# A change to a kernel

A Trainium2 kernel in raw Bass. Each change is traced through the code before it is run; then its result is given, and at the end why.

## The inputs

From the reference program:

~~~python
D_MODEL = 1024
BATCH = 1
SEQ = 1024
DEPTH = 2
DEC_BATCH = 1
DEC_SEQ = 32
PAST_LEN = 1024
CHUNK = 64
QBLOCK = 128
D_MIX = D_MODEL
M_HEADS = 8
M_DK = 64
M_DV = 64
M_WIDTH = M_HEADS * M_DV
A_HEADS = 8
NOPE_DIM = 64
ROPE_DIM = 32
V_DIM = 64
A_WIDTH = A_HEADS * V_DIM
Q_RANK = 256
KV_RANK = 256
ROPE_THETA = 10000.0
D_FF = -(-8 * D_MODEL // (3 * 256)) * 256
RMS_EPS = 1e-6
F_BIAS_INIT = 3.0
ATTN_SCALE = (NOPE_DIM + ROPE_DIM) ** -0.5
IN_SIZES = (M_HEADS * M_DK, M_HEADS * M_DK, M_WIDTH, M_WIDTH, 2 * M_HEADS, Q_RANK, KV_RANK, ROPE_DIM)
D_IN = 2 * M_HEADS * M_DK + 2 * M_WIDTH + 2 * M_HEADS + Q_RANK + KV_RANK + ROPE_DIM
kernel_name = "hymba_mlstm_mla_streaming_step"
_drawn_inputs = setup_inputs
def setup_inputs(seed: int = 0) -> dict:
    key = jax.random.key(seed)
    ks = jax.random.split(key, 24)
    f32 = jnp.float32
    def nrm(k, shape, scale):
        return jax.random.normal(k, shape, f32) * scale
    def gain(k, shape):
        return 1.0 + 0.05 * jax.random.normal(k, shape, f32)
    b_gates = jnp.concatenate([nrm(ks[8], (DEPTH, M_HEADS), 0.1),
                               F_BIAS_INIT + nrm(ks[9], (DEPTH, M_HEADS), 0.5)], axis=-1)
    return {
        "x_prompt": nrm(ks[0], (BATCH, SEQ, D_MODEL), 1.0),
        "x_sample": nrm(ks[1], (DEC_BATCH, DEC_SEQ, D_MODEL), 1.0),
        "cache_ckv": nrm(ks[2], (DEPTH, DEC_BATCH, PAST_LEN, KV_RANK), 1.0),
        "cache_krope": nrm(ks[3], (DEPTH, DEC_BATCH, PAST_LEN, ROPE_DIM), 1.0),
        "state_mlstm_C": nrm(ks[4], (DEPTH, DEC_BATCH, M_HEADS, M_DK, M_DV), 0.5),
        "state_mlstm_n": nrm(ks[5], (DEPTH, DEC_BATCH, M_HEADS, M_DK), 0.5),
        "state_mlstm_m": nrm(ks[6], (DEPTH, DEC_BATCH, M_HEADS), 1.0),
        "g_pre_mix": gain(ks[10], (DEPTH, D_MODEL)),
        "g_post_mix": gain(ks[11], (DEPTH, D_MODEL)),
        "g_pre_ffn": gain(ks[12], (DEPTH, D_MODEL)),
        "g_post_ffn": gain(ks[13], (DEPTH, D_MODEL)),
        "w_in": nrm(ks[7], (DEPTH, D_MODEL, D_IN), D_MODEL ** -0.5),
        "b_gates": b_gates,
        "g_mlstm_head": gain(ks[14], (DEPTH, M_WIDTH)),
        "g_q_norm": gain(ks[15], (DEPTH, Q_RANK)),
        "w_uq": nrm(ks[16], (DEPTH, Q_RANK, A_HEADS * (NOPE_DIM + ROPE_DIM)), Q_RANK ** -0.5),
        "g_kv_norm": gain(ks[17], (DEPTH, KV_RANK)),
        "w_ukv": nrm(ks[18], (DEPTH, KV_RANK, A_HEADS * (NOPE_DIM + V_DIM)), KV_RANK ** -0.5),
        "w_out": nrm(ks[19], (DEPTH, D_MIX, D_MODEL), D_MIX ** -0.5),
        "w_ffn_in": nrm(ks[20], (DEPTH, D_MODEL, 2 * D_FF), D_MODEL ** -0.5),
        "w_ffn_out": nrm(ks[21], (DEPTH, D_FF, D_MODEL), D_FF ** -0.5),
    }
def setup_inputs(seed=0):
    import zlib
    import numpy as np
    out = dict(_drawn_inputs(seed))
    spreads = {}
    factors = {'g_q_norm': 4.183}
    for name, (base, spread) in spreads.items():
        noise = np.random.default_rng([zlib.crc32(name.encode()), seed]).standard_normal(out[name].shape)
        drawn = base * np.exp(spread * noise) if base else spread * noise
        out[name] = jnp.asarray(drawn.astype(out[name].dtype))
    for name, factor in factors.items():
        out[name] = (out[name] * factor).astype(out[name].dtype)
    return out
~~~

## The kernel

This version passes the check below. Parts that the changes do not touch are left out, as marked.

~~~python
from contextlib import ExitStack
import concourse.bass as bass
from concourse import mybir
F32 = mybir.dt.float32
F32R = mybir.dt.float32r
ALU = mybir.AluOpType
ACT = mybir.ActivationFunctionType
AX = mybir.AxisListType.X
P = 128
D = 1024
KT = D // P
SEQ, DEC, PAST = 1024, 32, 1024
T = SEQ + DEC
NG = 3
TG = T // NG
LAYERS = 2
HEADS, HD = 8, 64
PAIRS = HEADS // 2
ROPE = 32
RANK = 256
# ... lines 21 to 26 left out
KEYS = T + PAST
HB = HD + 1
SLAB = 1024
BANK = 512
# ... lines 31 to 41 left out
SET_PAIRS, SET_OUT, SET_FFN = 1, (21, 0), (25, 4)
SET_USES = (91, 70)
TILES = 161
TILE_PAIRS, TILE_LATENT, TILE_OUT, TILE_FFN = 1, 17, 21, 29
NORMS = 6
# ... lines 47 to 51 left out
BLOCKS = [(_kt, _kt * P, 512) for _kt in range(4)] + [(_kt, max(512, _kt * P), SEQ) for _kt in range(8)]
# ... lines 53 to 55 left out
def encoder_step(nc, a, o):
    with ExitStack() as ctx:
        base = -(-nc.sbuf_base // 32) * 32
        room = (nc.sbuf_usable_end - base) // 32 * 32
        ctx.enter_context(nc.sbuf_tensor("arena", [P, room // 4], F32))
        place = [0]
        def home(name, col, cols, dt=F32, rows=P):
            return nc.alloc_sbuf_tensor_at(name, [rows, cols], dt, offset=base + 4 * col)
# ... lines 64 to 68 left out
        def sem(name):
            return ctx.enter_context(nc.semaphore(name))
        X = sb("residual", KT * T)
        Y = sb("branch", KT * T)
        STAGE = place[0]
# ... lines 74 to 77 left out
        W2 = sb("work", 2 * T)
        SS = sb("sum_squares", T)
        RS = sb("rstd", T)
        N4COL = place[0]
        N4 = sb("gates_by_token", CH * 32)
        UCOL = place[0]
        UROW = sb("b_minus_m", TP, rows=8)
        TRIG = home("trig", UCOL, T)[64:128, :]
        IDN = sb("identity", P)
        ONES = sb("ones", P)
# ... lines 88 to 96 left out
        SMALL = sb("small", 64)
# ... lines 98 to 100 left out
        PS = ctx.enter_context(nc.psum_tensor("acc", [P, 8 * BANK], F32))
        x_spill = nc.dram_tensor("x_spill", [P, KT * T], F32, kind="Internal").ap()
        def bank(b, w, rows=(0, P), off=0):
            return PS[rows[0]:rows[1], b * BANK + off:b * BANK + off + w]
        def pset(s, rows=(0, P)):
            return PS[rows[0]:rows[1], 3 * s * BANK:3 * (s + 1) * BANK].rearrange("p (n c) -> p n c", n=3)[:, :, 0:TG]
        def by(ap, n):
            return ap.rearrange("p (n c) -> p n c", n=n)
# ... lines 109 to 112 left out
        def xt(k):
            return X[:, k * T:(k + 1) * T]
        def yt(k):
            return Y[:, k * T:(k + 1) * T]
        QT, KTT, VT, OM = X[:, 0:TP], X[:, TP:2 * TP], X[:, 2 * TP:3 * TP], X[:, 3 * TP:3 * TP + T]
        KW = X[:, 4 * TP:5 * TP]
        VX = X[:, 5 * TP:5 * TP + CH * 2 * HB]
        C0 = 5 * TP + CH * 2 * HB
        CS = X[:, C0:C0 + 11 * 2 * HB]
        def cs(c, rows=(0, P), cols=(0, 2 * HB)):
            return X[rows[0]:rows[1], C0 + c * 2 * HB + cols[0]:C0 + c * 2 * HB + cols[1]]
        def gt(i, c0=0, c1=TP):
            return Y[0:8, i * TP + c0:i * TP + c1]
        G4 = 5 * TP
        QTS = (QT, Y[:, 4 * T:4 * T + TP])
        KTS = (KTT, Y[:, 4 * T + TP:4 * T + 2 * TP])
# ... lines 129 to 136 stand in the diff
        CQH, CQL = home("cq_hi", STAGE, 2 * T, F32R), home("cq_lo", STAGE + 2 * T, 2 * T, F32R)
        CKH, CKL = home("ckv_hi", STAGE + 4 * T, 2 * T, F32R), home("ckv_lo", STAGE + 6 * T, 2 * T, F32R)
        HEAD0, HEAD1 = STAGE + 8 * T, STAGE + 8 * T + 4 * SEQ
        QH = [home(f"q_hi{i}", c, SEQ, F32R) for i, c in enumerate((HEAD0, HEAD1))]
        QL = [home(f"q_lo{i}", c + SEQ, SEQ, F32R) for i, c in enumerate((HEAD0, HEAD1))]
        KH = [home(f"k_hi{i}", c + 2 * SEQ, SEQ, F32R) for i, c in enumerate((HEAD0, HEAD1))]
# ... lines 143 to 152 stand in the diff
        PTT = Y[:, 4 * T:4 * T + 2048]
        QS, PT9 = home("sample_q", N4COL, 256), home("sample_p_new", N4COL, 256)
        KRF = Y[64:96, 6 * T:6 * T + KEYS]
        KRRAW = 7 * T
        VN = X[:, 0:8 * 768]
        QF = X[0:96, 6144:6144 + SEQ]
        KF = X[0:64, 7168:7168 + SEQ], W2[0:64, T:T + SEQ]
        WUKT = W2[0:64, 0:2048]
        PR = [SS[:, 0:BANK], SS[:, BANK:2 * BANK], RS[:, 0:BANK], RS[:, BANK:2 * BANK]]
# ... lines 162 to 164 left out
        raw_free = [sem("raw_free0"), sem("raw_free1")]
        slab_ready = [sem(f"slab_ready{i}") for i in range(3)]
        slab_free = [sem(f"slab_free{i}") for i in range(3)]
        tile_done = sem("tile_done")
        emptied = [sem("set_emptied0"), sem("set_emptied1")]
# ... lines 170 to 176 stand in the diff
        gate_exps, gate_turned, gates_ready = sem("gate_exps"), sem("gate_turned"), sem("gates_ready")
        m_stored = sem("m_stored")
        mixer_cleared = sem("mixer_cleared")
        state_loaded, state_stored, states_ready = sem("state_loaded"), sem("state_stored"), sem("states_ready")
        chain_done, vx_tail, kv_turned, vx_ready, kw_ready, upd_ready = sem("chain_done"), sem("vx_tail"), sem("kv_turned"), sem("vx_ready"), sem("kw_ready"), sem("upd_ready")
        u_split, u_ready, pt_ready = sem("u_split"), sem("u_ready"), sem("pt_ready")
# ... lines 183 to 185 left out
        cache_loaded, rows_known = sem("cache_loaded"), sem("rows_known")
        lat_scaled, lat_hi, lat_ready = sem("lat_scaled"), sem("lat_hi"), sem("lat_ready")
        cache_turned, cache_taken, new_taken = sem("cache_turned"), sem("cache_taken"), sem("new_taken")
        kr_mul, kr_turned, kr_full = sem("kr_mul"), sem("kr_turned"), sem("kr_full")
# ... lines 190 to 213 left out
        def _(sp):
# ... lines 215 to 225 left out
            for l in range(LAYERS):
                one = bass.ds(l, 1)
                sp.wait_ge(raw_free[0], l * RAW_USES[0] + 1)
                g = RAW[:, 0:SLAB].rearrange("p (k c) -> p k c", k=KT)
                for dst, src, n in ((0, COL_G, 8), (32, COL_G + 8, 8), (64, COL_KR, 32), (96, COL_KR + 16, 16), (112, COL_KR, 16)):
                    sp.dma_start(g[:, :, dst:dst + n], w_in[one, :, :, src:src + n].rearrange("l p k c -> (l p) k c")).then_inc(gate_raw_landed, 16)
# ... lines 232 to 246 left out
                for p in range(PAIRS - 1):
                    for i in range(3):
                        pair_slab(p + 1, i)
                    sp.wait_ge(chain_done, l * PAIRS + p + 1)
# ... lines 251 to 254 left out
                sp.wait_ge(chain_done, (l + 1) * PAIRS)
                latent_slab(3)
                store_states(PAIRS - 1)
                for k in range(2):
                    sp.wait_ge(raw_free[k], l * RAW_USES[k] + RAW_UQ[k] + 1)
                    hs = RAW[:, k * SLAB:(k + 1) * SLAB].rearrange("p (h c) -> p h c", h=HEADS)
                    for dst, src, n in ((0, 0, 96), (96, 80, 16), (112, 64, 16)):
                        sp.dma_start(hs[:, :, dst:dst + n], w_uq[one, :, k, :, src:src + n].rearrange("l p h c -> (l p) h c")).then_inc(uq_landed[k], 16)
# ... lines 263 to 287 left out
        def _(pool):
# ... lines 289 to 291 left out
            def split(l, slot, use, landed, count, to=None, to_use=None):
# ... lines 293 to 297 left out
                pool.tensor_tensor(hi, raw, ONES[:, 0:1].broadcast_to([P, SLAB]), ALU.mult)
# ... lines 299 to 305 left out
                    pool.wait_ge(hi_ready, (l * 2 + i) * KT + k + 1)
                    pool.tensor_tensor(HL[:, k * T:(k + 1) * T], yt(k), HH[:, k * T:(k + 1) * T], ALU.subtract).then_inc(h_ready_pool, 1)
            with pool.Fori(0, LAYERS) as l:
                split(l, 0, 0, gate_raw_landed, (l + 1) * 16 * 5)
                before_norm(l, 0)
# ... lines 311 to 324 stand in the diff
                    for e in range(2):
                        raw = RAW[:, k * SLAB:(k + 1) * SLAB].rearrange("p (h s c) -> p s h c", s=2, h=HEADS)[:, e]
                        hi, lo = wide(WKH[:, k * SLAB:(k + 1) * SLAB])[:, e], wide(WKL[:, k * SLAB:(k + 1) * SLAB])[:, e]
                        pool.tensor_tensor(hi, raw, ONES[:, 0:1].unsqueeze(2).broadcast_to([P, HEADS, HD]), ALU.mult)
                        pool.drain()
# ... lines 330 to 332 left out
                places = IDN[96:112, 96:104].unsqueeze(2).broadcast_to([16, 8, 64])
                column = lambda c: RC[96:112, c:c + 1].unsqueeze(2).broadcast_to([16, 8, 64])
                def constant_rows(i):
                    pool.tensor_tensor(chunk(KH[i], 0), column(0), column(0), ALU.mult)
                    pool.tensor_tensor(chunk(KH[i], 1), places, column(0), ALU.add)
# ... lines 338 to 340 left out
                    pool.tensor_tensor(chunk(QH[i], 0), places, column(1), ALU.mult)
                    pool.tensor_tensor(chunk(QH[i], 1), column(2), column(2), ALU.mult)
# ... lines 343 to 346 left out
                    pool.tensor_tensor(KL[i][64:96], KRF[:, 0:SEQ], KH[i][64:96], ALU.subtract)
# ... lines 348 to 360 left out
                pool.wait_ge(lat_ready, l * 4 + 4)
                pool.wait_ge(new_taken, l + 1)
                one32 = ONES[:, 0:1].unsqueeze(2).broadcast_to([P, 32, HD])
                pool.tensor_tensor(VN.rearrange("p (j c) -> p j c", c=192)[:, :, 64:128], one32, one32, ALU.mult).then_inc(v_ones, 1)
# ... lines 365 to 386 left out
        def _(pe):
# ... lines 388 to 393 left out
            def wait_set(l, s, use):
                pe.wait_ge(emptied[s], l * SET_USES[s] + use + 1)
# ... lines 396 to 423 left out
            def mean_square(l, i, summed, count, total=SS):
                pe.wait_ge(summed, count)
                for n in range(NG):
                    mm = pe.matmul(bank(n, TG), ONES[:, :], total[:, n * TG:(n + 1) * TG], start=True, stop=True)
                mm.then_inc(ms_ready, 1)
            def sum_squares(l, i):
                for k in range(KT):
# ... lines 431 to 434 left out
                    mm.then_inc(sq_added if k < KT - 1 else ms_ready, 1)
# ... lines 436 to 446 left out
            with pe.Fori(0, LAYERS) as l:
                sum_squares(l, 0)
                mm = product(l, 0, 0, 0, 0, ready=h_tile(l, 0))
                mm.then_inc(tile_done, 1)
                pe.drain().then_inc(slab_free[0], 1)
                def fill(p, a, b):
                    for t in range(a, b):
# ... lines 454 to 456 left out
                        if k == KT - 1:
                            mm.then_inc(tile_done, 1)
                def mlstm(p, par):
# ... lines 460 to 467 left out
                    pe.transpose(bank(7, P, off=P), KTS[par][:, last], IDN[:, :]).then_inc(kv_turned, 1)
# ... lines 469 to 487 left out
                    pe.wait_ge(u_split, l + 1)
                    pe.wait_ge(states_ready, u + 1)
                    u_rows(0)
                    for g in range(3):
# ... lines 492 to 519 left out
                        for c in range(CG):
                            mm = pe.transpose(bank(6, P, off=c * P), HBUF[:, c * P:(c + 1) * P], IDN[:, :])
# ... lines 522 to 526 left out
                for c in range(CH):
                    mm = pe.transpose(PS[:, 3 * BANK + c * P:3 * BANK + (c + 1) * P], X[:, G4 + c * P:G4 + (c + 1) * P], IDN[:, :])
                for j in range(PAIRS):
                    mm = pe.matmul(bank(6, CH, off=j * CH), SEL[:, j * P:(j + 1) * P], SMALL[0:8, 40:40 + CH], start=True, stop=True)
                mm.then_inc(gate_turned, 1)
                fill(0, 2 * KT, 4 * KT)
                pe.drain().then_inc(slab_free[1], 1)
                pe.wait_ge(gates_ready, l + 1)
                mlstm(0, 0)
                mlstm(1, 1)
# ... lines 537 to 552 stand in the diff
                    h, k = j // 2, j % 2
                    out, src = PS[0:64, 3 * BANK + j * P:3 * BANK + (j + 1) * P], RAW[:, k * SLAB + h * P:k * SLAB + h * P + 64]
                    if j == 0:
                        pe.matmul(out, src, IDN[:, :], start=True, stop=True)
# ... lines 557 to 566 stand in the diff
                            w, x = slice(k * SLAB + h * P, k * SLAB + (h + 1) * P), slice(k * T + n * BANK, k * T + (n + 1) * BANK)
                            mm = three(bank(n, BANK), SH[:, w], SL[:, w], CQH[:, x], CQL[:, x], k == 0, k == 1)
                    mm.then_inc(q_proj, 1)
                    if h == HEADS - 1:
                        pe.drain().then_inc(slab_free[0], 1)
                        pe.drain().then_inc(slab_free[1], 1)
                def k_pair(p):
                    for n in range(2):
                        for k in range(2):
                            w, x = slice(k * SLAB + p * P, k * SLAB + (p + 1) * P), slice(k * T + n * BANK, k * T + (n + 1) * BANK)
                            mm = three(bank(n, BANK), WKH[:, w], WKL[:, w], CKH[:, x], CKL[:, x], k == 0, k == 1)
# ... lines 578 to 580 left out
                    for j in range(j0, j1):
                        i, k0, k1 = MAX_BLOCKS[j]
                        if j >= len(banks):
                            pe.wait_ge(smax_taken, hd * NM + j - len(banks) + 1)
                        pe.matmul(bank(banks[j % len(banks)], k1 - k0), QH[i2][0:MROWS, i * P:(i + 1) * P], KH[i2][0:MROWS, k0:k1], start=True, stop=True)                          .then_inc(smax_ready, 1)
# ... lines 586 to 592 stand in the diff
                q_head(0)
                for h in range(HEADS):
                    for k in range(2):
                        w, x = slice(k * SLAB + h * P, k * SLAB + (h + 1) * P), slice(k * T + SEQ, k * T + T)
                        mm = three(bank(2, DEC, off=h * DEC), SH[:, w], SL[:, w], CQH[:, x], CQL[:, x], k == 0, k == 1)
# ... lines 598 to 600 left out
                for c in range(CH):
                    w = P if c < CH - 1 else DEC
# ... lines 603 to 605 left out
                    for j in range(2):
                        pe.transpose(bank(b, P, (0, w), j * P), X[:, (2 + j) * T + c * P:(2 + j) * T + c * P + w], IDN[:, :])
                    pe.transpose(bank(b, ROPE, (0, w), 2 * P), KRF[:, c * P:c * P + w], IDN[64:96, 64:96]).then_inc(nat_turned, 1)
                pe.wait_ge(sq_nope, l + 1)
                for h in range(HEADS):
                    for k in range(2):
                        mm = pe.matmul(bank(7, DEC, off=k * 256 + h * DEC), WUKT[:, (2 * h + k) * P:(2 * h + k + 1) * P],
                                       QS[0:64, h * DEC:(h + 1) * DEC], start=True, stop=True)
                mm.then_inc(absorbed, 1)
                pe.wait_ge(lat_ready, l * 4 + 4)
                pe.wait_ge(wkv_ready, (l + 1) * 2)
                for kt in range(8):
                    b = 3 + kt % 4
                    if kt >= 4:
                        pe.wait_ge((v_even, v_odd)[kt % 2], l * 4 + (kt - 4) // 2 + 1)
                    else:
                        pe.wait_ge(nat_staged, l * CH + (9 if kt == 0 else kt + 5))
# ... lines 623 to 650 left out
                for e in range(2):
# ... lines 652 to 656 left out
                    pe.transpose(PS[0:DEC, at + SEQ:at + SEQ + P], src[:, 0:DEC], IDN[:, :]).then_inc(ss_turned, 1)
# ... lines 658 to 677 left out
                def scores(h, b):
                    hd, i2 = l * HEADS + h, h % 2
                    kt, q0, q1 = BLOCKS[b]
# ... lines 681 to 688 left out
                def mixed(h, b):
                    hd = l * HEADS + h
                    kt, q0, q1 = BLOCKS[b]
# ... lines 692 to 700 left out
                    pe.matmul(PS[:, 6 * BANK + q0:6 * BANK + q1], VN[:, v:v + P], PR[b % 4][:, 0:q1 - q0], start=kt == 0,
                              stop=kt == (3 if b < NHALF else 7)).then_inc(pv_done, 1)
# ... lines 703 to 727 left out
                with pe.Fori(0, KT // 2) as m:
                    product(l, 0, SLAB_OUT[0] + m, 0, SET_OUT[0] + m, ready=lambda k: pe.wait_ge(mix_ready, l * KT + k + 1)).then_inc(tile_done, 1)
                    product(l, 1, SLAB_OUT[1] + m, 1, SET_OUT[1] + m, frees=(0,)).then_inc(tile_done, 1)
# ... lines 731 to 733 left out
                def inner(step, s, set_use, frees, ready=None):
                    slot, use = step
                    product(l, slot, use, s, set_use, frees, ready).then_inc(tile_done, 1)
                def outer(g, slots, s0, set_uses, frees):
# ... lines 738 to 740 left out
                    for m in range(KT):
# ... lines 742 to 753 left out
                        mm.then_inc(tile_done, 1)
# ... lines 755 to 781 left out
        def _(act):
            def square(l, i, k, src):
                act.activation(W2[:, (k % 2) * T:(k % 2 + 1) * T], src, ACT.Square).then_inc(sq_ready, 1)
# ... lines 785 to 790 left out
            def rstd(l, i, width, out=RS):
                act.wait_ge(ms_ready, l * NORMS + i + 1)
                act.activation(by(out[:, 0:T], 3), pset(0), ACT.Ln, bias=CONST[:, 0:1], scale=1.0 / width)
                act.drain()
                act.activation(out[:, 0:T], out[:, 0:T], ACT.Exp, scale=-0.5).then_inc(rs_ready, 1)
            def hi_of_h(l, i):
                for k in range(KT):
                    act.wait_ge(scaled, l * 2 * KT + i * KT + k + 1)
                    act.activation(HH[:, k * T:(k + 1) * T], yt(k), ACT.Copy).then_inc(hi_ready, 1)
            act.dma_start(IDN[:, :], a["identity"]).then_inc(const_loaded, 16)
# ... lines 801 to 807 left out
            act.dma_start(W2[0:DEC, 0:D], a["x_sample"][0, :, :]).then_inc(x_loaded[4], 16)
            with nc.allow_non_contiguous_dma("gains, once"):
# ... lines 810 to 813 left out
                act.dma_start(by(GM[:, :], LAYERS), a["g_mlstm_head"].rearrange("l (k p) -> p l k", p=P),
# ... lines 815 to 826 left out
                act.dma_start(ONES[:, :], a["ones"]).then_inc(const_loaded, 16)
                act.dma_start(SMALL[:, :], a["zeros"]).then_inc(const_loaded, 16)
                act.dma_start(TRIG, a["trig"]).then_inc(const_loaded, 16)
            act.wait_ge(const_loaded, CONSTS)
            with act.Fori(0, LAYERS) as l:
                one = bass.ds(l, 1)
                act.preload_act_table_set("natural_log_exp_and_others")
                squares_of_x(l, 0, x_ready)
# ... lines 835 to 847 stand in the diff
                        act.activation(by(dst[:, 0:T], 3), pset(0), func, scale=scale).then_inc(emptied[0], 1)
                act.wait_ge(f_ready, l + 1)
                act.activation(gt(3, 0, T), gt(2, 0, T), ACT.Exp)
                act.drain()
# ... lines 852 to 855 left out
                act.activation(SMALL[0:8, 40:40 + CH], SMALL[0:8, 30:30 + CH], ACT.Exp)
                act.activation(X[0:8, G4:G4 + TP], gt(1), ACT.Exp).then_inc(gate_exps, 1)
                act.activation(X[32:40, G4:G4 + TP], gt(4), ACT.Exp).then_inc(gate_exps, 1)
                act.activation(X[64:72, G4:G4 + TP], gt(2), ACT.Exp, scale=-1.0).then_inc(gate_exps, 1)
                act.activation(X[96:104, G4:G4 + TP], gt(0), ACT.Copy).then_inc(gate_exps, 1)
                with nc.allow_non_contiguous_dma("last m of each head"):
                    act.dma_start(o["m_prompt"][one, 0, :].rearrange("l h -> h l"), SMALL[0:8, 7:8], allow_slow_non_contiguous=True).then_inc(m_stored, 16)
                    act.dma_start(o["m_sample"][one, 0, :].rearrange("l h -> h l"), SMALL[0:8, 8:9], allow_slow_non_contiguous=True).then_inc(m_stored, 16)
                def mlstm(p, par):
                    u = l * PAIRS + p
# ... lines 866 to 869 left out
                    act.activation(vx[:, CH - 1:CH], bank(7, P).rearrange("p (c h e) -> p c h e", c=1, h=2), ACT.Copy).then_inc(vx_tail, 1)
                    act.activation(vx[:, 0:CH - 1], PS[:, 3 * BANK:5 * BANK].rearrange("p (c h e) -> p c h e", c=CH - 1, h=2), ACT.Copy).then_inc(vx_ready, 1)
                    def exps(g):
# ... lines 873 to 875 left out
                        for h in range(2):
                            for c in range(CG):
                                q = PTG[g % 2][:, (3 * h + c) * P:(3 * h + c + 1) * P]
                                j = (g * CG + c) * 32 + 24 + h
                                bias = N4[:, j + 2 * p:j + 2 * p + 1] if isinstance(p, int) else N4[:, bass.ds(j + 2 * p, 1)]
# ... lines 881 to 883 left out
                    for h in range(2):
                        r, j = (64 * h, 64 * h + 64), HB * h
                        act.dma_start(cs(10, r, (j, j + HD)), a["state_mlstm_C"][one, 0, bass.ds(2 * p + h, 1), :, :].rearrange("l h d e -> (l h d) e"))\
                           .then_inc(state_loaded, 16)
                        act.dma_start(cs(10, r, (j + HD, j + HB)), a["state_mlstm_n"][one, 0, bass.ds(2 * p + h, 1), :].rearrange("l h d -> (l h d)").unsqueeze(1))\
                           .then_inc(state_loaded, 16)
                    for g in range(3):
# ... lines 891 to 896 left out
                        act.activation(SMALL[:, 48:54], SMALL[:, 48:54], ACT.Ln, bias=CONST[:, 0:1], scale=1.0 / HD)
                        act.drain()
                        act.activation(SMALL[:, 48:54], SMALL[:, 48:54], ACT.Exp, scale=-0.5).then_inc(rr_ready, 1)
                        fill(p + 1, 1 - par, f + 4, f + 8)
                    fill(p + 1, 1 - par, 30, 32)
                fill(0, 0, KT, 4 * KT)
                mlstm(0, 0)
# ... lines 904 to 926 stand in the diff
                def q_nope_part(h):
                    hd = l * HEADS + h
                    act.wait_ge(q_proj, hd + 1)
                    if h:
                        act.wait_ge(q_split, hd)
                    act.activation(QF[0:64], PS[0:64, 0:SEQ], ACT.Copy).then_inc(q_nope, 1)
                def q_hi_part(h):
                    act.drain()
                    act.wait_ge(qf_ready, l * HEADS + h + 1)
                    act.activation(QH[h % 2][0:96], QF, ACT.Copy).then_inc(qhi_ready, 1)
                def k_hi_part(h):
                    act.wait_ge(kf_ready, l * HEADS + h + 1)
                    act.activation(KH[h % 2][0:64], KF[h % 2], ACT.Copy).then_inc(khi_ready, 1)
                q_nope_part(0)
                act.wait_ge(sq_proj, l + 1)
                act.activation(QS[0:64, :], bank(2, 256, (0, 64)), ACT.Copy).then_inc(sq_nope, 1)
                act.wait_ge(kr_full, l + 1)
                act.activation(KH[0][64:96], KRF[:, 0:SEQ], ACT.Copy).then_inc(krope_hi, 1)
                for c in range(CH):
                    w = P if c < CH - 1 else DEC
                    act.wait_ge(nat_turned, l * CH + c + 1)
                    act.activation(NAT[0:w, c * 288:(c + 1) * 288], bank(3 + c % 4, 288, (0, w)), ACT.Copy).then_inc(nat_staged, 1)
# ... lines 949 to 952 left out
                act.dma_start(o["new_ckv_prompt"][one, 0, :, :].rearrange("l (c t) e -> t (l c) e", t=P), rows[:, :, 0:RANK]).then_inc(nat_stored, 16)
                act.dma_start(o["new_krope_prompt"][one, 0, :, :].rearrange("l (c t) e -> t (l c) e", t=P), rows[:, :, RANK:288]).then_inc(nat_stored, 16)
                act.dma_start(o["new_ckv_sample"][one, 0, :, :].rearrange("l t c -> (l t) c"), NAT[0:DEC, last:last + RANK]).then_inc(nat_stored, 16)
                act.dma_start(o["new_krope_sample"][one, 0, :, :].rearrange("l t c -> (l t) c"), NAT[0:DEC, last + RANK:last + 288]).then_inc(nat_stored, 16)
                v4 = VN.rearrange("p (t j c) -> p t j c", t=8, j=PAIRS)
                act.wait_ge(lat_ready, l * 4 + 4)
                act.wait_ge(new_taken, l + 1)
                for kt in range(0, 8, 2):
                    act.wait_ge(v_proj, l * 8 + kt + 1)
                    src = bank(3 + kt % 4, BANK).rearrange("p (j e c) -> p j e c", j=PAIRS, e=2)
                    act.activation(v4[:, kt, :, 0:64], src[:, :, 0], ACT.Copy)
                    act.activation(v4[:, kt, :, 128:192], src[:, :, 1], ACT.Copy).then_inc(v_even, 1)
                k_hi_part(0)
                for e in range(2):
                    act.wait_ge(ss_max, l * 2 + e + 1)
                    act.activation(by((SS, RS)[e][:, 0:T], 3), pset(1 - e), ACT.Exp, bias=SMALL[:, 22 + e:23 + e], scale=SCALE,
                                   accum_out=SMALL[:, 24 + e:25 + e]).then_inc(ss_exp, 1)
                act.wait_ge(ss_turned, l * 2 + 2)
                act.activation(PTT.rearrange("p (t c) -> p t c", t=8)[:, :, P:2 * P], by(PS[:, 0:SEQ], 8), ACT.Copy)
                act.activation(PT9[0:DEC, P:2 * P], bank(2, P, (0, DEC)), ACT.Copy).then_inc(pt_second, 1)
                act.wait_ge(ss_mixed, l + 1)
                act.activation(OCH[:, :], bank(7, 512), ACT.Copy).then_inc(oc_hi, 1)
# ... lines 975 to 981 left out
                for h in range(HEADS):
                    hd, n = l * HEADS + h, h + 1
                    for b in range(NB):
                        kt, q0, q1 = BLOCKS[b]
# ... lines 986 to 993 left out
                        if n == 1 and b == 3:
                            act.wait_ge(attn_out, l + 1)
                            act.wait_ge(nat_stored, (l + 1) * 64)
                            act.activation(KH[1][64:96], KRF[:, 0:SEQ], ACT.Copy).then_inc(krope_hi, 1)
# ... lines 998 to 1006 left out
                act.dma_start(X[:, :], x_spill).then_inc(x_back, 16)
                for k in range(KT):
                    act.activation(HH[:, k * T:(k + 1) * T], yt(k), ACT.Copy).then_inc(mix_hi, 1)
                with act.Fori(0, KT // 2) as m:
                    for i in range(2):
                        act.wait_ge(emptied[i], l * SET_USES[i] + SET_OUT[i] + m + 2)
# ... lines 1013 to 1018 left out
                act.wait_ge(tile_done, l * TILES + TILE_FFN + 1)
                act.activation(by(W2[:, 0:T], 3), pset(0), ACT.Silu).then_inc(emptied[0], 1)
                with act.Fori(0, FG - 1) as g:
                    base = l * TILES + TILE_FFN + 12 * g
                    act.wait_ge(tile_done, base + 3)
                    act.wait_ge(ff_ready, (l * FG + g) * 2 + 1)
                    act.activation(by(W2[:, T:2 * T], 3), pset(0), ACT.Silu).then_inc(emptied[0], 1)
                    act.wait_ge(tile_done, base + 5)
                    act.activation(by(W2[:, 0:T], 3), pset(0), ACT.Silu).then_inc(emptied[0], 1)
                act.wait_ge(tile_done, l * TILES + TILE_FFN + 12 * (FG - 1) + 3)
                act.wait_ge(ff_ready, (l * FG + FG - 1) * 2 + 1)
                act.activation(by(W2[:, T:2 * T], 3), pset(0), ACT.Silu).then_inc(emptied[0], 1)
# ... lines 1031 to 1037 left out
            for c in range(CH):
                act.wait_ge(out_staged, c + 1)
                if c < CH - 1:
                    act.dma_start(o["y_prompt"][0, c * P:(c + 1) * P, :], Y[:, c * D:(c + 1) * D]).then_inc(out_stored, 16)
                else:
                    act.dma_start(o["y_sample"][0, :, :], W2[0:DEC, 0:D]).then_inc(out_stored, 16)
            act.wait_ge(out_stored, 16 * CH)
            act.wait_ge(m_stored, 32 * LAYERS)
            act.wait_ge(state_stored, 16 + 128 * PAIRS * LAYERS)
            act.wait_ge(nat_stored, 64 * LAYERS)
        @block.vector
        def _(dve):
            def add_square(l, i, k, n):
                dve.drain()
                dve.wait_ge(sq_ready, (l * 4 + i) * KT + k + 1)
                dve.tensor_tensor(SS[:, :], SS[:, :], W2[:, n * T:(n + 1) * T], ALU.add).then_inc(sq_added, 1)
            def normed(l, i, norm):
                dve.wait_ge(rs_ready, l * NORMS + norm + 1)
# ... lines 1056 to 1067 left out
            def residual(l, norm, gain, signal):
                dve.wait_ge(rs_ready, l * NORMS + norm + 1)
                for k in range(KT):
# ... lines 1071 to 1073 left out
                    dve.tensor_tensor(xt(k), xt(k), yt(k), ALU.add).then_inc(signal, 1)
            for s in range(2):
                dve.memset(SH[:, s * SLAB:(s + 1) * SLAB].bitcast(F32), 0.0).then_inc(slab_free[s], 1)
                dve.memset(RS[:, 32 + 8 * s:40 + 8 * s], 0.0).then_inc(emptied[s], 1)
            dve.memset(RH[:, 2 * T:2 * T + SLAB].bitcast(F32), 0.0).then_inc(slab_free[2], 1)
            dve.memset(RS[:, 0:8], 0.0).then_inc(mout_done, 1)
            dve.memset(RS[:, 16:24], 0.0).then_inc(state_stored, 16)
# ... lines 1081 to 1091 left out
            dve.memset(SMALL[0:8, 60:61], 0.0).then_inc(rows_known, 1)
            for c in range(CH):
# ... lines 1094 to 1096 left out
                dve.tensor_copy(X[:, :].rearrange("p (k c) -> p k c", k=KT)[:, :, c * P:c * P + w], src).then_inc(in_taken, 1)
            dve.drain()
            dve.memset(RS[:, 24:32], 0.0).then_inc(x_ready, KT)
            with dve.Fori(0, LAYERS) as l:
# ... lines 1101 to 1104 left out
                dve.wait_ge(tile_done, l * TILES + 1)
# ... lines 1106 to 1108 left out
                dve.tensor_copy(g3(1), pset(0, (32, 40))).then_inc(emptied[0], 1)
# ... lines 1110 to 1112 left out
                dve.scalar_tensor_tensor(out=gt(2, 0, T), in0=gt(1, 0, T), scalar=-1.0, in1=gt(1, 0, T), op0=ALU.mult, op1=ALU.min).then_inc(f_ready, 1)
# ... lines 1114 to 1143 left out
                dve.memset(SMALL[0:8, 60:61], 0.0).then_inc(args_ready, 1)
# ... lines 1145 to 1148 left out
                dve.tensor_tensor(ULO[:, :], UROW[:, :], UHI[:, :], ALU.subtract).then_inc(u_split, 1)
# ... lines 1150 to 1154 left out
                dve.memset(SMALL[0:8, 60:61], 0.0).then_inc(gates_ready, 1)
# ... lines 1156 to 1161 left out
                dve.memset(SMALL[0:8, 60:61], 0.0).then_inc(mixer_cleared, 1)
                def mlstm(p, par):
# ... lines 1164 to 1173 left out
                    dve.tensor_tensor(kw[:, CH - 1:CH], bank(7, P, off=P).rearrange("p (c h e) -> p c h e", c=1, h=2),
                                      per_token(1, CH - 1, CH, HD), ALU.mult).then_inc(kw_ready, 1)
                    dve.wait_ge(upd_ready, u + 1)
                    dve.wait_ge(state_stored, u * 128 + 16)
                    dve.tensor_tensor(X[:, C0 + 2 * HB:C0 + 10 * 2 * HB].rearrange("p (g c e) -> p g c e", g=3, c=3),
                                      PS[:, 3 * BANK:6 * BANK].rearrange("p (g r) -> p g r", g=3)[:, :, 0:6 * HB].rearrange("p g (c e) -> p g c e", c=3),
                                      BM[:, :].unsqueeze(1).unsqueeze(1).broadcast_to([P, 3, 3, 2 * HB]), ALU.mult).then_inc(states_ready, 1)
# ... lines 1181 to 1190 left out
                    for g in range(3):
# ... lines 1192 to 1204 left out
                        dve.scalar_tensor_tensor(out=r6, in0=den, scalar=-1.0, in1=den, op0=ALU.mult, op1=ALU.max)
# ... lines 1206 to 1209 left out
                        dve.reciprocal(SMALL[:, 32:38], SMALL[:, 32:38])
                        dve.drain()
                        wide = lambda ap: ap.rearrange("p (c h) -> p c h", c=3).unsqueeze(3).broadcast_to([P, 3, 2, HD])
                        dve.tensor_tensor(c6(HBUF), c6(T1)[:, :, :, 0:HD], wide(SMALL[:, 32:38]), ALU.mult)
                        dve.drain()
                        dve.tensor_tensor(SQ, HBUF, HBUF, ALU.mult)
                        dve.drain()
                        dve.tensor_reduce(SMALL[:, 48:54], SQ.rearrange("p (c e) -> p c e", c=6), AX, ALU.add).then_inc(ms_head, 1)
                        dve.wait_ge(rr_ready, n + 1)
                        dve.tensor_tensor(c6(HBUF), c6(HBUF), wide(SMALL[:, 48:54]), ALU.mult).then_inc(hn_ready, 1)
                        dve.wait_ge(ht_ready, n + 1)
                        w = 384 if g < 2 else 256 + DEC
                        dve.scalar_tensor_tensor(out=Y[:, ds(p * T + g * 384, w)], in0=bank(6, w), scalar=GM[:, bass.ds(l * PAIRS + p, 1)],
                                                 in1=OMS[par][:, g * 384:g * 384 + w], op0=ALU.mult, op1=ALU.mult).then_inc(mout_done, 1)
                        if g == 0:
                            chain(CH - 1, CH)
                            dve.memset(SMALL[0:8, 60:61], 0.0).then_inc(chain_done, 1)
                mlstm(0, 0)
# ... lines 1228 to 1236 stand in the diff
                        t = X[:, (2 * i + j) * T:(2 * i + j + 1) * T]
                        dve.scalar_tensor_tensor(out=t, in0=t, scalar=GC[:, bass.ds(l * 4 + 2 * i + j, 1)], in1=LRS[i][:, 0:T],
                                                 op0=ALU.mult, op1=ALU.mult).then_inc(lat_scaled, 1)
                def latent_lo(i):
                    for j in range(2):
                        dve.wait_ge(lat_hi, l * 4 + 2 * i + j + 1)
# ... lines 1243 to 1256 stand in the diff
                    hd = l * HEADS + h
                    dve.wait_ge(q_proj, hd + 1)
                    dve.tensor_tensor(W2[64:128, T:T + SEQ], PS[64:128, 0:SEQ], TRIG[:, 0:SEQ], ALU.mult).then_inc(q_rope, 1)
                    dve.drain()
                    if h:
                        dve.wait_ge(q_split, hd)
                    dve.tensor_tensor(QF[64:96], W2[64:96, T:T + SEQ], W2[96:128, T:T + SEQ], ALU.add).then_inc(qf_ready, 1)
                def k_parts(p):
                    dve.wait_ge(k_proj, l * PAIRS + p + 1)
                    if p:
                        dve.wait_ge(k_split, l * HEADS + 2 * p)
                    for e in range(2):
                        dve.tensor_copy(KF[e], PS[64 * e:64 * e + 64, 0:SEQ]).then_inc(kf_ready, 1)
                def max_parts(h, j0, j1, banks):
                    for j in range(j0, j1):
                        i, k0, k1 = MAX_BLOCKS[j]
                        col = MAXT[:, 8 + i:9 + i] if k0 == 0 else SMALL[:, 26 + i:27 + i]
                        dve.wait_ge(smax_ready, (l * HEADS + h) * NM + j + 1)
                        dve.tensor_reduce(col, bank(banks[j % len(banks)], k1 - k0), AX, ALU.max).then_inc(smax_taken, 1)
                def max_whole():
                    dve.drain()
                    dve.tensor_tensor(MAXT[:, 12:16], MAXT[:, 12:16], SMALL[:, 30:34], ALU.max).then_inc(max_ready, 1)
                def max_rows(h, b):
                    dve.wait_ge(m_turned, l * HEADS + h + 1)
                    dve.tensor_tensor(by(QH[h % 2][96:112], 8), bank(b, P, (0, 16)).unsqueeze(1).broadcast_to([16, 8, P]),
                                      DM[:, :].unsqueeze(2).broadcast_to([16, 8, P]), ALU.mult).then_inc(m_ready, 1)
                dve.wait_ge(state_stored, (l + 1) * PAIRS * 128 + 16)
# ... lines 1284 to 1289 left out
                dve.tensor_tensor(QS[64:96, :], W2[64:96, T:T + 256], W2[96:128, T:T + 256], ALU.add).then_inc(sq_rope, 1)
# ... lines 1291 to 1295 left out
                for kt in range(1, 8, 2):
                    dve.wait_ge(v_proj, l * 8 + kt + 1)
                    src = bank(3 + kt % 4, BANK).rearrange("p (j e c) -> p j e c", j=PAIRS, e=2)
                    dve.tensor_copy(v4[:, kt, :, 0:64], src[:, :, 0])
                    dve.tensor_copy(v4[:, kt, :, 128:192], src[:, :, 1]).then_inc(v_odd, 1)
                k_parts(0)
                for e in range(2):
# ... lines 1303 to 1305 left out
                    dve.tensor_scalar(SMALL[:, 22 + e:23 + e], SMALL[:, 20 + e:21 + e], -SCALE, None, ALU.mult).then_inc(ss_max, 1)
                for e in range(2):
# ... lines 1308 to 1311 left out
                    dve.tensor_scalar(p, p, SMALL[:, 26 + e:27 + e], None, ALU.mult).then_inc(ss_probs, 1)
# ... lines 1313 to 1316 left out
                dve.tensor_copy(PT9[0:DEC, 0:P], bank(5, P, (0, DEC))).then_inc(pt_first, 1)
# ... lines 1318 to 1326 left out
                def finish(h, e):
# ... lines 1328 to 1330 left out
                    dve.tensor_tensor(Y[r, at:at + BANK], PS[r, (6 + e) * BANK:(7 + e) * BANK], W2[r, e * BANK:(e + 1) * BANK], ALU.mult).then_inc(prompt_out, 1)
# ... lines 1332 to 1352 left out
                with dve.Fori(0, KT // 2) as m:
                    for i in range(2):
                        dve.wait_ge(tile_done, l * TILES + TILE_OUT + 2 * m + i + 1)
                        dve.tensor_copy(by(Y[:, bass.ds((2 * m + i) * T, T)], 3), pset(i)).then_inc(emptied[i], 1)
# ... lines 1357 to 1365 left out
                def inner(g, j, tile, gate_emptied):
                    w, f = slice(j * T, (j + 1) * T), slice(j * T, (j + 1) * T)
                    dve.wait_ge(tile_done, tile + 1)
                    dve.wait_ge(emptied[0], gate_emptied)
                    dve.tensor_tensor(by(W2[:, w], 3), pset(1), by(W2[:, w], 3), ALU.mult).then_inc(emptied[1], 1)
# ... lines 1371 to 1373 left out
                    dve.tensor_tensor(RL[:, f], W2[:, w], RH[:, f], ALU.subtract).then_inc(ff_ready, 1)
                def outer(tile, s0, last=False):
                    for m in range(KT):
                        s = (s0 + m) % 2
                        dve.wait_ge(tile_done, tile + m + 1)
                        dve.tensor_tensor(by(yt(m), 3), pset(s), by(yt(m), 3), ALU.add).then_inc(emptied[s], 1)
# ... lines 1380 to 1448 left out
~~~

## The check

Each version is built for the chip and then run in the instruction-level simulator with its race detector on. The run must end, and the outputs must be finite and agree with the reference within bounds. A version can fail by a data race, a semaphore race, a deadlock, NaN or inf, wrong values, a read of memory that it has not written, or a refusal by the build. The simulator fills memory that was never written with NaN and refuses most reads of bytes that still belong to an earlier tile.

## Change 1, to the kernel above

~~~diff
--- before.py
+++ after.py
@@ -129,8 +129,6 @@
         OMS = (OM, RS)
         PTG = (W2[:, 0:6 * P], Y[:, 4 * T + 2 * TP:4 * T + 2 * TP + 6 * P])
         WT = W2[:, 6 * P:12 * P]
-        LSQ = (W2[:, 0:T], W2[:, T:2 * T]), (X[:, 4 * T:5 * T], RS[:, :])
-        LSUM = SS, X[:, 4 * T:5 * T]
         LRS = RS, W2[:, 0:T]
         T1 = W2[:, 12 * P:12 * P + 3 * 2 * HB]
         HBUF, SQ = SS[:, 0:3 * P], SS[:, 3 * P:6 * P]
@@ -143,10 +141,11 @@
         KL = [home(f"k_lo{i}", c + 3 * SEQ, SEQ, F32R) for i, c in enumerate((HEAD0, HEAD1))]
         NAT, QA = home("latent_rows", HEAD1, CH * 288), home("sample_absorbed", HEAD1 + CH * 288, 512)
         OCH, OCL = home("sample_latent_hi", HEAD1 + CH * 288, 512, F32R), home("sample_latent_lo", HEAD1 + CH * 288 + 512, 512, F32R)
-        CKN = home("cache_krope_rows", HEAD1 + 4 * SEQ, 256)
         W0 = STAGE + 16 * T
         WKH, WKL = home("w_ukv_hi", W0, 2 * SLAB, F32R), home("w_ukv_lo", W0 + 2 * SLAB, 2 * SLAB, F32R)
         CN = home("cache_ckv_rows", W0 + 4 * SLAB, 2048)
+        LSQ = X[:, 4 * T:5 * T], home("cq_square", W0 + 2560, T), W2[:, 0:T], W2[:, T:2 * T]
+        CKN = home("cache_krope_rows", W0 + 2560 + T, 256)
         UHI, ULO = home("u_hi", W0, TP, F32R, 8), home("u_lo", W0 + TP, TP, F32R, 8)
         IDR, CMR = home("identity_r", W0 + 2 * TP, P, F32R), home("causal_r", W0 + 2 * TP + P, P, F32R)
         CT = Y[:, 4 * T:6 * T]
@@ -170,7 +169,7 @@
         x_ready, x_spilled, x_back = sem("x_ready"), sem("x_spilled"), sem("x_back")
         in_turned, in_taken = sem("in_turned"), sem("in_taken")
         sq_ready, sq_added = sem("sq_ready"), sem("sq_added")
-        csq_ready, csq_added = sem("csq_ready"), sem("csq_added")
+        csq_ready = sem("csq_ready")
         ms_ready, rs_ready = sem("ms_ready"), sem("rs_ready")
         scaled, hi_ready, h_ready, h_ready_pool = sem("scaled"), sem("hi_ready"), sem("h_ready"), sem("h_ready_pool")
         f_ready, softplus_ready, args_ready = sem("f_ready"), sem("softplus_ready"), sem("args_ready")
@@ -311,14 +310,15 @@
                 with pool.Fori(0, PAIRS) as p:
                     for i in range(4):
                         plain_split(l, i % 2, RAW_PAIRS[i % 2] + 2 * p + i // 2, 1 - i % 2)
+                pool.wait_ge(u_split, l + 1)
+                pool.tensor_tensor(Y[64:128, KRRAW:KRRAW + T], Y[64:128, KRRAW:KRRAW + T], TRIG, ALU.mult).then_inc(kr_mul, 1)
+                pool.drain()
                 for i in range(4):
                     plain_split(l, i % 2, RAW_LATENT[i % 2] + i // 2, 1 - i % 2)
                 for k in range(2):
                     split(l, k, RAW_UQ[k], uq_landed[k], (l + 1) * 48, k, SLAB_UQ[k])
-                pool.wait_ge(tile_done, l * TILES + TILE_OUT)
-                pool.wait_ge(csq_added, l * 2 + 1)
-                pool.tensor_tensor(W2[64:128, T:2 * T], Y[64:128, KRRAW:KRRAW + T], TRIG, ALU.mult).then_inc(kr_mul, 1)
-                pool.drain()
+                pool.wait_ge(lat_ready, l * 4 + 2)
+                pool.wait_ge(kr_full, l + 1)
                 wide = lambda t: t.rearrange("p (s h c) -> p s h c", s=2, h=HEADS)
                 for k in range(2):
                     pool.wait_ge(raw_landed[k], (l * RAW_PLAIN + RAW_UKV[k] - (2 - k) + 1) * 16)
@@ -537,16 +537,27 @@
                 mlstm(2, 0)
                 mlstm(PAIRS - 1, 1)
                 pe.wait_ge(mout_done, l * PAIRS * 3 + PAIRS * 3 + 1)
-                mean_square(l, 1, csq_added, l * 2 + 1)
                 pe.wait_ge(cache_loaded, (l + 1) * 32)
-                for kt in range(2):
+                for t in range(8):
+                    mm = pe.transpose(PS[0:ROPE, 5 * BANK + t * P:5 * BANK + (t + 1) * P], CKN[:, t * ROPE:(t + 1) * ROPE], IDN[:, :])
+                mm.then_inc(kr_turned, 1)
+                def cache_half(kt, b):
                     for t in range(8):
-                        mm = pe.transpose(PS[:, 3 * BANK + (kt * 8 + t) * P:3 * BANK + (kt * 8 + t + 1) * P],
-                                          CN[:, t * 256 + kt * P:t * 256 + (kt + 1) * P], IDN[:, :])
-                mm.then_inc(cache_turned, 1)
+                        mm = pe.transpose(PS[:, b * BANK + t * P:b * BANK + (t + 1) * P], CN[:, t * 256 + kt * P:t * 256 + (kt + 1) * P], IDN[:, :])
+                    mm.then_inc(cache_turned, 1)
+                def latent_squares(i):
+                    for j in range(2):
+                        pe.wait_ge(csq_ready, l * 4 + 2 * i + j + 1)
+                        for n in range(NG):
+                            mm = pe.matmul(bank(n, TG), ONES[:, :], LSQ[2 * i + j][:, n * TG:(n + 1) * TG], start=j == 0, stop=j == 1)
+                    mm.then_inc(ms_ready, 1)
+                cache_half(0, 3)
+                latent_squares(0)
+                pe.wait_ge(kr_full, l + 1)
+                cache_half(1, 5)
                 pe.wait_ge(rs_ready, l * NORMS + 2)
-                mean_square(l, 2, csq_added, l * 2 + 2, LSUM[1])
-                pe.wait_ge(cache_taken, l + 1)
+                latent_squares(1)
+                pe.wait_ge(cache_taken, (l + 1) * 2)
                 for k in range(2):
                     pe.wait_ge(raw_landed[k], (l * RAW_PLAIN + RAW_UKV[k] - (2 - k) + 1) * 16)
                 for j in range(2 * HEADS):
@@ -557,10 +568,6 @@
                     else:
                         mm = pe.transpose(out, src, IDN[:, :])
                 mm.then_inc(wuk_turned, 1)
-                pe.wait_ge(rs_ready, l * NORMS + 3)
-                for t in range(8):
-                    mm = pe.transpose(PS[0:ROPE, t * P:(t + 1) * P], CKN[:, t * ROPE:(t + 1) * ROPE], IDN[:, :])
-                mm.then_inc(kr_turned, 1)
                 def q_head(h):
                     for n in range(2):
                         for k in range(2):
@@ -586,7 +593,7 @@
                 def turn_max(h, b):
                     pe.wait_ge(max_ready, l * HEADS + h + 1)
                     pe.transpose(bank(b, P, (0, 16)), MAXT[:, :], IDN[:, :]).then_inc(m_turned, 1)
-                pe.wait_ge(kr_full, l + 1)
+                pe.wait_ge(rs_ready, l * NORMS + 3)
                 pe.wait_ge(lat_ready, l * 4 + 2)
                 wait_slab(l, 0, SLAB_UQ[0])
                 wait_slab(l, 1, SLAB_UQ[1])
@@ -835,13 +842,17 @@
                 act.dma_start(x_spill, X[:, :]).then_inc(x_spilled, 16)
                 act.dma_start(CN[:, :].rearrange("p (t c) -> p t c", t=8),
                               a["cache_ckv"][one, 0, :, :].rearrange("l (t p) c -> p (l t) c", p=P)).then_inc(cache_loaded, 16)
+                act.dma_start(CKN[:, :].rearrange("p (t c) -> p t c", t=8),
+                              a["cache_krope"][one, 0, :, :].rearrange("l (t p) c -> p (l t) c", p=P)).then_inc(cache_loaded, 16)
                 rstd(l, 0, D)
                 hi_of_h(l, 0)
                 def fill(p, par, a, b):
                     for i in range(a // KT, b // KT):
                         act.wait_ge(tile_done, l * TILES + TILE_PAIRS + 4 * p + i + 1)
-                        if isinstance(p, int) and p == PAIRS:
+                        if p == PAIRS:
                             dst, func, scale = X[:, i * T:(i + 1) * T], ACT.Copy, 1.0
+                            if i < 2:
+                                act.activation(by(LSQ[i], 3), pset(0), ACT.Square).then_inc(csq_ready, 1)
                         else:
                             dst, func, scale = ((QTS[par], ACT.Copy, 1.0), (KTS[par], ACT.Copy, HD ** -0.5), (VT, ACT.Copy, 1.0),
                                                 (OMS[par], ACT.Sigmoid, 1.0))[i]
@@ -904,23 +915,23 @@
                 mlstm(1, 1)
                 mlstm(2, 0)
                 mlstm(PAIRS - 1, 1)
+                act.drain()
                 act.wait_ge(mout_done, (l + 1) * PAIRS * 3 + 1)
-                act.dma_start(CKN[:, :].rearrange("p (t c) -> p t c", t=8),
-                              a["cache_krope"][one, 0, :, :].rearrange("l (t p) c -> p (l t) c", p=P)).then_inc(cache_loaded, 16)
-                act.drain()
-                for i in range(2):
-                    for j in range(2):
-                        act.activation(LSQ[i][j], X[:, (2 * i + j) * T:(2 * i + j + 1) * T], ACT.Square).then_inc(csq_ready, 1)
-                act.wait_ge(csq_added, l * 2 + 2)
+                for j in range(2, 4):
+                    act.activation(LSQ[j], X[:, j * T:(j + 1) * T], ACT.Square).then_inc(csq_ready, 1)
                 rstd(l, 1, RANK, LRS[0])
-                act.wait_ge(cache_turned, l + 1)
-                act.activation(CT.rearrange("p (k c) -> p k c", k=2)[:, :, DEC:T], by(PS[:, 3 * BANK:7 * BANK], 2), ACT.Copy).then_inc(cache_taken, 1)
-                for i in range(2):
-                    if i == 1:
-                        rstd(l, 2, RANK, LRS[1])
+                def cache_half(kt, b):
+                    act.wait_ge(cache_turned, l * 2 + kt + 1)
+                    act.activation(CT[:, kt * T + DEC:(kt + 1) * T], PS[:, b * BANK:b * BANK + PAST], ACT.Copy).then_inc(cache_taken, 1)
+                def latent_hi(i):
                     for j in range(2):
                         act.wait_ge(lat_scaled, l * 4 + 2 * i + j + 1)
                         act.activation((CQH, CKH)[i][:, j * T:(j + 1) * T], X[:, (2 * i + j) * T:(2 * i + j + 1) * T], ACT.Copy).then_inc(lat_hi, 1)
+                cache_half(0, 3)
+                latent_hi(0)
+                rstd(l, 2, RANK, LRS[1])
+                cache_half(1, 5)
+                latent_hi(1)
                 act.wait_ge(wuk_turned, l + 1)
                 act.activation(WUKT, PS[0:64, 3 * BANK:7 * BANK], ACT.Copy).then_inc(wuk_taken, 1)
                 act.wait_ge(state_stored, (l + 1) * PAIRS * 128 + 16)
@@ -1228,9 +1239,6 @@
                 mlstm(1, 1)
                 mlstm(2, 0)
                 mlstm(PAIRS - 1, 1)
-                for i in range(2):
-                    dve.wait_ge(csq_ready, l * 4 + 2 * i + 2)
-                    dve.tensor_tensor(LSUM[i][:, 0:T], LSQ[i][0], LSQ[i][1], ALU.add).then_inc(csq_added, 1)
                 def scale_latent(i):
                     dve.wait_ge(rs_ready, l * NORMS + 2 + i)
                     for j in range(2):
@@ -1243,14 +1251,15 @@
                         dve.tensor_tensor((CQL, CKL)[i][:, j * T:(j + 1) * T], X[:, (2 * i + j) * T:(2 * i + j + 1) * T],
                                           (CQH, CKH)[i][:, j * T:(j + 1) * T], ALU.subtract).then_inc(lat_ready, 1)
                 dve.wait_ge(kr_mul, l + 1)
-                dve.tensor_tensor(KRF[:, 0:T], W2[64:96, T:2 * T], W2[96:128, T:2 * T], ALU.add)
+                dve.tensor_tensor(KRF[:, 0:T], Y[64:96, KRRAW:KRRAW + T], Y[96:128, KRRAW:KRRAW + T], ALU.add)
+                dve.drain()
+                dve.wait_ge(kr_turned, l + 1)
+                dve.tensor_copy(KRF[:, T:KEYS], PS[0:ROPE, 5 * BANK:5 * BANK + PAST])
+                dve.drain()
+                dve.memset(SMALL[0:8, 60:61], 0.0).then_inc(kr_full, 1)
                 scale_latent(0)
                 latent_lo(0)
                 scale_latent(1)
-                dve.wait_ge(kr_turned, l + 1)
-                dve.tensor_copy(KRF[:, T:KEYS], PS[0:ROPE, 0:PAST])
-                dve.drain()
-                dve.memset(SMALL[0:8, 60:61], 0.0).then_inc(kr_full, 1)
                 latent_lo(1)
                 dve.tensor_copy(CT.rearrange("p (k c) -> p k c", k=2)[:, :, 0:DEC], by(X[:, 2 * T:4 * T], 2)[:, :, SEQ:T]).then_inc(new_taken, 1)
                 def q_rope_part(h):
~~~

### Trace

1. Hunks in diff order.
- Buffers: `LSUM` is gone. `LSQ` becomes four tiles: `X[:, 4T:5T]`, `cq_square` at W0+2560, and the two halves of `W2`. `CKN` moves to W0+2560+T.
- Semaphores: `csq_added` is gone.
- Pool: the rope multiply moves earlier and works in place on `Y[64:128, KRRAW:...]` after `u_split`. The waits on `tile_done` and `csq_added` become waits on `lat_ready` and `kr_full`.
- PE: the krope transposes go first, into banks 5-6. The cache transposes become halves on banks 3-4 and 5-6. `latent_squares` replaces `mean_square`, into banks 0-2. The wait before `q_head` becomes `rs_ready`.
- ACT: `CKN` loads at layer start. `fill` squares latent tiles 0 and 1 from PSUM. Only tiles 2 and 3 are squared after the mixer. Cache copies and latent hi parts interleave.
- DVE: the two sums go; KRF is completed before `scale_latent(0)`.

2. Space at W0, with T=1056 and TP=1152. UHI is 0..1152, ULO ..2304, IDR ..2432, CMR ..2560. `cq_square` is 2560..3616 and `CKN` 3616..3872. CN starts at 4096. Neither new tile touches a u-row tile or CN. Both lie under WKL (2048..4096), so the Pool writer there needs an order.

3. Does Pool write WKL too early? It now passes `pool.wait_ge(lat_ready, l * 4 + 2)` and `pool.wait_ge(kr_full, l + 1)`. `lat_ready` 2 follows `rs_ready`, which follows the `ms_ready` raised after PE has read `cq_square`. `kr_full` follows `kr_turned`, raised after PE has read `CKN`. PE reads UHI, IDR and CMR earlier in its own order, so `ms_ready` covers them too. Both waits are sufficient.

4. `CKN` and CN are loaded back to back, each adding 16 to `cache_loaded`; PE waits for `(l+1)*32`. That is the full count for both, and layer 1 issues its loads only after `squares_of_x(l, 0, x_ready)`. No partial count is trusted. Who held those bytes before lies partly in omitted placement lines.

5. Is `LSQ[0]` free when ACT writes it? X columns 4224..5280 cover the end of OM (..4512) and part of KW (4608..5760). The offset `f` is set in an omitted line, so the place of tile 0 in its group stays open here. DVE computes the statistic after waiting `upd_ready`, by which time PE has read KW for all nine chunks. OM belongs to pair 2, finished earlier on DVE. The write is likely ordered.

6. The Square precedes the Copy, and only the Copy increments `emptied[0]`. ScalarE's queue is strict FIFO. `csq_ready` rises 1, 2 from `fill`, then 3, 4 after the mixer, matching `l*4 + 2*i + j + 1`. The operands are legal: PSUM read, fp32 SBUF write, 3x352 view.

7. Pool's rope: `u_split` comes from DVE after its gate work. TRIG rows 64-127 do not meet UROW rows 0-7. KRRAW is columns 7392..8448; the parity-1 q, k and PTG tiles end at 4224+2304+768=7296. The result stays in place and DVE waits `kr_mul`. KRF columns 6336..7392 lie over the old KTS and PTG, but DVE writes after its last `ht_ready` wait, when PE is past them. The cached part of KRF overwrites KRRAW only after a drain.

8. PSUM for the transposes: krope takes 1024 columns at bank 5, so banks 5-6. Bank 6 was last read by DVE under `mout_done`, for which PE waits. `cache_half(1, 5)` waits `kr_full`, after DVE's copy. The `wuk` transposes wait for `cache_taken` `(l+1)*2`. These orders hold.

9. Now banks 0-2, which `latent_squares(0)` overwrites with `start=j == 0`. Who read `pset(0)` last? Latent tiles 0..3 all go through set 0. ACT's `fill(p + 1, 1 - par, 30, 32)` at p=3 gives `range(3, 4)`, so i=3: it waits `tile_done` `TILE_PAIRS + 16 + 3 + 1`, then copies `by(X[3T:4T])` from `pset(0)` and increments `emptied[0]`.

10. What orders that copy before the new matmul? PE waits in turn:
- `mout_done` `l*12 + 13`, from DVE. Its last increment needs `ht_ready` (PE) and, before that, `rr_ready` for group 2. ACT raises `rr_ready` before it reaches `fill(30, 32)`, so this says nothing of tile 3.
- `cache_loaded`, from DMAs issued at layer start.
- `csq_ready` `l*4 + 1` and `l*4 + 2`, from Squares of tiles 0 and 1, both before the tile 3 copy in ACT order.
- `kr_full` comes only after `latent_squares(0)`.

11. Could the product's set wait help? `wait_set` for tile 3 covers the emptying of tile 2. The emptying of tile 3 is consumed by the next set-0 product, use `SET_OUT[0]` = 21, far later. `latent_squares` has no wait on `emptied[0]`.

12. In the earlier code `mean_square` waited `csq_added`, which followed `csq_ready` raised by squares that ACT issued after all four fills and a drain. That chain covered tile 3. With squares 0 and 1 moved into `fill`, it no longer does. The PE mixer's tail is partly omitted; no printed line there waits on `emptied[0]` for the fourth latent tile.

13. Effect: PE may write banks 0-2 while ACT still reads them, all 128 partitions. The Trainium skill's PSUM page says a TensorE write and a ScalarE read on one bank and quadrant must be semaphore-guarded. The sixteen transposes on PE may make the timing usually harmless, but issue distance is not an order.

14. The second use is sound: `latent_squares(1)` waits `rs_ready` `l*6 + 2`, raised after ACT's Ln has read the banks, and `csq_ready` 4, raised after ACT's fills.

15. Deadlock check: PE raises `kr_turned` before waiting `kr_full`; DVE needs `kr_mul` (Pool, early) and `kr_turned`. ACT's first cache half needs `cache_turned` 1, raised before `latent_squares(0)`. No cycle appears.

16. Weighing: one fault stands, the unguarded reuse of banks 0-2 against ACT's copy of latent tile 3. Values would probably be right by timing, so the forecast is that the race detector objects first. An omitted PE wait is the main way this could be wrong.

Verdict before the run: it fails with a data race (chance of passing: 20 in 100).

### Result

The version failed with a data race.

~~~text
PsumBankConflict: PSUM bank conflict (core 0): PE WRITE(acc) and the earlier Activation READ(acc) both use PSUM bank 0, partitions 0-31, and nothing orders them: the earlier instruction is Activation instruction #204 and engine PE is only synchronized with Activation instructions through #203.
Prior Instruction I-7034 : ACT Activation wait:S[tile_done]>=R[Activation_tmp_7031] out=[dt.float32@residual_49_set+3168:[[8448, 128], [1, 1056]]] in=[dt.float32@acc_set:[[4096, 128], [512, 3], [1, 352]], 0, 1, 0] func=ActivationFunctionType.Copy  update:S[set_emptied0]++1
Current Instruction I-3437 :  PE Matmult wait:S[csq_ready]>=R[PE_tmp_1718] out=[dt.float32@acc_set:[[4096, 128], [1, 352]]] in=[dt.float32@residual_49_set+4224:[[8448, 128], [1, 352]], dt.float32@ones_65_set:[[128, 128], [1, 128]]] start_tensor_calc=True stop_tensor_calc=False tile_size=(128, 128) tile_position=(0, 0) 
~~~

## Trying a fix

Steps 9 to 12 found it. Activation #204 is the Copy to `residual` column 3168, which is 3T, so latent tile 3. The PE matmul on bank 0 reads `residual` column 4224, `LSQ[0]`, and its `csq_ready` wait reaches only Activation #203. It needs `emptied[0]` after 21 emptyings.

~~~diff
--- before.py
+++ after.py
@@ -553,4 +553,5 @@
                     mm.then_inc(ms_ready, 1)
                 cache_half(0, 3)
+                wait_set(l, 0, SET_OUT[0])
                 latent_squares(0)
                 pe.wait_ge(kr_full, l + 1)
~~~

Set 0 is used once by the gates, 16 times by the pairs and 4 times by the latents: 21. With the initial increment, `wait_set` asks for `l * 91 + 22`, the count that tile 3's Copy gives. Its `tile_done` comes from earlier PE work, so no cycle arises, and the next increment follows a later PE product. The remaining risk is a second race hidden behind this one, most likely over `cq_square`, the moved `CKN` or the early rope multiply. Chance of passing: 77 in 100.

The patched version passed the check.

The run confirms that the wait removes the reported conflict and that no hidden race, count fault or deadlock shows in the simulator; the patched version was not run on a chip. It cures the fault. "its `csq_ready` wait reaches only Activation #203" is a misreading: that wait reaches tile 0's Square, and #203 is PE's whole knowledge, likely through `mout_done`. Overlap of `latent_squares(0)` with tile 3's copy was the fault itself, so no allowed overlap is lost. Waiting before `cache_half(0, 3)` would hold the transposes too.

## Why change 1 failed

The rule that decides the case is on the Trainium skill's PSUM page: two engines on one bank and quadrant need a guard. By that page an actual overlap raises `PSUM_COLLISION` and corrupts reads, so results on a chip can be wrong; whether the accesses overlap in time was not run.

Before the change, `csq_added` protected these banks, because it needed Squares that ACT issued after every fill and a drain.

The trace in hindsight. Steps 9 to 12 decided it, and they hold but for one wait in step 10: the last reader of banks 0-2 was found first, then each PE wait was shown to stop short of it.

Step 10 lists the `csq_ready` wait for `l*4 + 2` among those before the new matmul, but it stands only after the first three matmuls.

Step 5 lacked `f`, set in an omitted line, and steps 11 and 12 leaned on partly omitted PE code. The message settles that no hidden wait ordered tile 3's copy. The pass of the patched version settles, for the simulator, the doubts on KW, KRF, `CKN` and deadlock. Step 16's "probably right" values were not tested.

To carry over. When a producer's signal is moved earlier in its queue, list the later accesses by that engine that the old wait also covered. Here a matmul reusing PSUM banks 0-2 needed its own wait on the set being emptied.
